# A change to a kernel

A Trainium2 kernel in Tile. Each change is traced through the code before it is run; then its result is given, and at the end why.

## The inputs

From the reference program:

~~~python
D_MODEL = 1024
BATCH = 1
SEQ = 1024
DEPTH = 1
N_HEADS = 8
QK_NOPE_DIM = 64
QK_ROPE_DIM = 32
V_HEAD_DIM = 64
Q_LORA_RANK = 384
KV_LORA_RANK = 256
ROPE_THETA = 10000.0
Q_BLOCK = 128
SSM_CHANNELS = D_MODEL // 2
SSM_GROUP = 16
SSM_GROUPS = SSM_CHANNELS // SSM_GROUP
SSM_STATE = 64
SSM_DIRS = 2
DT_MIN = 1e-3
DT_MAX = 1e-1
FFN_HIDDEN = ((8 * D_MODEL // 3 + 255) // 256) * 256
N_BRANCHES = 2
EPS = 1e-6
SPLITS = [Q_LORA_RANK, Q_LORA_RANK + KV_LORA_RANK, Q_LORA_RANK + KV_LORA_RANK + QK_ROPE_DIM, Q_LORA_RANK + KV_LORA_RANK + QK_ROPE_DIM + SSM_CHANNELS]
IN_COLS = Q_LORA_RANK + KV_LORA_RANK + QK_ROPE_DIM + SSM_CHANNELS + N_BRANCHES * D_MODEL
kernel_name = 'hybrid_mla_s5_sandwich_adaln_block'
_first_inputs = setup_inputs
_narrow_inputs = setup_inputs
~~~

The reference program's inputs, by name, type and shape:

~~~text
x: float32 [1, 1024, 1024]
c: float32 [1, 1024]
positions: int32 [1, 1024]
w_ada: float32 [1, 1024, 6144]
b_ada: float32 [1, 6144]
g_pre_mix: float32 [1, 1024]
g_post_mix: float32 [1, 1024]
g_pre_ffn: float32 [1, 1024]
g_post_ffn: float32 [1, 1024]
w_in: float32 [1, 1024, 3232]
g_q_norm: float32 [1, 384]
g_kv_norm: float32 [1, 256]
w_uq: float32 [1, 384, 768]
w_uk: float32 [1, 256, 512]
w_uv: float32 [1, 256, 512]
w_attn_out: float32 [1, 512, 1024]
ssm_lambda_re: float32 [1, 2, 32, 64]
ssm_lambda_im: float32 [1, 2, 32, 64]
ssm_log_dt: float32 [1, 2, 32]
ssm_b_re: float32 [1, 2, 32, 64, 16]
ssm_b_im: float32 [1, 2, 32, 64, 16]
ssm_c_re: float32 [1, 2, 32, 16, 64]
ssm_c_im: float32 [1, 2, 32, 16, 64]
ssm_d: float32 [1, 512]
w_glu: float32 [1, 512, 2048]
w_mix_out: float32 [1, 1024, 1024]
w_ffn_in: float32 [1, 1024, 5632]
w_ffn_out: float32 [1, 2816, 1024]
~~~

## The kernel

This version passes the check below. Parts that the changes do not touch are left out, as marked.

~~~python
import math
from contextlib import ExitStack
import numpy as np
import concourse.bass as bass
import concourse.tile as tile
from concourse import mybir
F32 = mybir.dt.float32
F32R = mybir.dt.float32r
I32 = mybir.dt.int32
AF = mybir.ActivationFunctionType
ALU = mybir.AluOpType
PSUM = bass.MemoryType.PSUM
DRAM = bass.MemoryType.DRAM
P = 128
S = 1024
D = 1024
KD = D // P
HF = 512
NH = 8
EPS = 1e-6
SCALE = (64 + 32) ** -0.5
MAGIC = 12582912.0
TWO_PI = 2.0 * math.pi
PI_F = 3.1415925
NJ = 8
NG = 32
GB = 4
NBLK = NG // GB
FGROUPS = [4, 4, 4, 4, 3, 3]
KEEP0, ADA0, ADAN = 2, 18, 2
def _split_const(v, bits):
    m, e = math.frexp(v)
    hi = math.ldexp(math.floor(m * (1 << bits)), e - bits)
    return hi, v - hi
# ... lines 35 to 37 left out
LN2_HI, LN2_LO = 0.693359375, -2.12194440e-4
class Ops:
    def __init__(self, nc, eng=None):
        self.nc = nc
        self.eng = eng or nc.vector
    def tt(self, o, a, b, op):
        return self.eng.tensor_tensor(o, a, b, op=op)
    def ts(self, o, a, s1, op0, s2=None, op1=None):
        if s2 is None:
            return self.nc.vector.tensor_scalar(o, a, s1, None, op0=op0)
        return self.nc.vector.tensor_scalar(o, a, s1, s2, op0=op0, op1=op1)
    def stt(self, o, a, s, b, op0, op1):
        return self.nc.vector.scalar_tensor_tensor(o, a, s, b, op0=op0, op1=op1)
    def cmul(self, ore, oim, are, aim, bre, bim, t1, t2, t3, t4, conj_b=False):
        tt = self.tt
        tt(t1, are, bre, ALU.mult)
        tt(t2, aim, bim, ALU.mult)
        tt(t3, are, bim, ALU.mult)
        tt(t4, aim, bre, ALU.mult)
        if conj_b:
            tt(ore, t1, t2, ALU.add)
            tt(oim, t4, t3, ALU.subtract)
        else:
            tt(ore, t1, t2, ALU.subtract)
            tt(oim, t4, t3, ALU.add)
def _body(tc, a, out, tap=lambda *x: None):
    nc = tc.nc
    V, A_, PE, G, SY = nc.vector, nc.scalar, nc.tensor, nc.gpsimd, nc.sync
    ops = Ops(nc)
    tt, ts, stt, cmul = ops.tt, ops.ts, ops.stt, ops.cmul
    pops = Ops(nc, nc.gpsimd)
    es = ExitStack()
    def pool(name, bufs=1, space=None, side=None, stack=None):
        kw = {}
        if space is not None:
            kw["space"] = space
        if side is not None:
            kw["side"] = side
        return (stack or es).enter_context(tc.tile_pool(name=name, bufs=bufs, **kw))
    dram = pool("dram", space=DRAM)
    const = pool("const")
    udram = dram.tile([NJ, 512, P], F32, name="udram")
    ydram = dram.tile([P, NG * P], F32, name="ydram")
    kdram = dram.tile([NG, 16, 240], F32, name="kdram")
    pdram = dram.tile([6, P, S], F32, name="pdram")
    gdram = dram.tile([16, P, S], F32, name="gdram")
    rdram = dram.tile([2, 16, S], F32, name="rdram")
    cst = const.tile([P, 147], F32, name="cst")
# ... lines 86 to 91 left out
    ones = const.tile([P, P], F32, name="ones")
    V.memset(ones, 1.0)
    hpi = const.tile([P, 1], F32, name="hpi")
    V.memset(hpi, math.pi / 2)
    vecs = const.tile([P, 85], F32, name="vecs")
# ... lines 97 to 99 left out
    g_pre2, g_post2 = vecs[:, 64:72], vecs[:, 72:80]
    g_q, g_kv = vecs[:, 80:83], vecs[:, 83:85]
    ada = const.tile([P, 48], F32, name="ada")
    sil = const.tile([P, D], F32, name="sil")
    pending = []
    def later(dst, src):
        pending.append((dst, src))
    def flush():
        while pending:
            A_.dma_start(*pending.pop(0))
    class WStream:
        def __init__(self, wp, tiles, cap, bufs, tag="w"):
            self.wp, self.tiles, self.cap, self.bufs, self.tag = wp, tiles, cap, bufs, tag
            self.raw, self.spl, self.keep = {}, {}, {}
            self.nd = self.ns = self.ng = 0
        def _new(self, kind, dt, b):
            return self.wp.tile([P, self.cap], dt, name=self.tag + kind, tag=self.tag + kind, bufs=b)
        def load(self, n=1):
            for _ in range(n):
                if self.nd < len(self.tiles):
                    src, w = self.tiles[self.nd]
                    t = self._new("raw", F32, self.bufs[0])[:, 0:w]
                    SY.dma_start(t, src)
                    self.raw[self.nd] = t
                    self.nd += 1
        def split(self, n=1):
            for _ in range(n):
                if self.ns < len(self.tiles):
                    if self.nd <= self.ns:
                        self.load()
                    i = self.ns
                    w = self.tiles[i][1]
                    t = self.raw.pop(i)
                    if i in self.keep:
                        hi, lo = (self.keep[i].tile([P, w], F32R, name=f"{self.tag}{n}{i}") for n in ("hi", "lo"))
                    else:
                        hi = self._new("hi", F32R, self.bufs[1])[:, 0:w]
                        lo = self._new("lo", F32R, self.bufs[1])[:, 0:w]
                    A_.copy(hi, t)
                    tt(lo, t, hi.bitcast(F32), ALU.subtract)
                    self.spl[i] = (hi, lo)
                    self.ns += 1
        def get(self, ahead=1, more=2):
            i = self.ng
            self.ng += 1
            if self.ns <= i + ahead:
                self.split(i + ahead + 1 - self.ns)
            self.load(max(0, self.ns + more - self.nd))
            return self.spl.pop(i)
    def mm3(ps, w, rhi, rlo, k, first, last):
        whi, wlo = w
        c = slice(k * P, (k + 1) * P)
        PE.matmul(ps, whi[:, c], rhi, start=first, stop=False)
        PE.matmul(ps, whi[:, c], rlo, start=False, stop=False)
        PE.matmul(ps, wlo[:, c], rhi, start=False, stop=last)
    def reduce_angle(q, x):
        for sc in (8192.0, 1.0):
            ts(q, x, 1.0 / (TWO_PI * sc), ALU.mult)
            ts(q, q, MAGIC, ALU.add)
            ts(q, q, MAGIC, ALU.subtract)
            for cc in (C1, C2, C3):
                stt(x, q, -cc * sc, x, ALU.mult, ALU.add)
        ts(x, x, PI_F, ALU.min, -PI_F, ALU.max)
    def sincos(x, q, s, c):
        A_.activation(s, x, AF.Sin)
        A_.activation(q, x, AF.Abs)
        A_.activation(c, q, AF.Sin, scale=-1.0, bias=hpi)
    def exp_acc(pl, o, x, n):
        k = pl.tile([P, n], F32, name="ex_k", tag="ex_k")
        r = pl.tile([P, n], F32, name="ex_r", tag="ex_r")
        q = pl.tile([P, n], F32, name="ex_q", tag="ex_q")
        ki = pl.tile([P, n], I32, name="ex_i", tag="ex_i")
# ... lines 172 to 183 left out
        tt(o, q, ki.bitcast(F32), ALU.mult)
    def norm_sums(ps, src, first=True, last=True):
        w = src.shape[1] // P
        for j in range(w):
            PE.matmul(ps[:, j:j + 1], src[:, j * P:(j + 1) * P], ones[:, 0:1], start=first and j == 0,
                      stop=last and j == w - 1)
    def norm_rstd(ps, n, w):
        q, y, t = (const.tile([P, NJ], F32, name=f"nq{i}", tag=f"nq{i}", bufs=2)[:, 0:w] for i in range(3))
        ts(q, ps[:, 0:w], 1.0 / n, ALU.mult, EPS, ALU.add)
        V.tensor_copy(t, q.bitcast(I32))
        ts(t, t, -0.5, ALU.mult, 1597463007.0, ALU.add)
        V.tensor_copy(y.bitcast(I32), t)
        for _ in range(3):
            tt(t, y, y, ALU.mult)
            tt(t, t, q, ALU.mult)
            ts(t, t, -0.5, ALU.mult, 1.5, ALU.add)
            tt(y, y, t, ALU.mult)
        return y
    def norm_spread(ps, y, d):
        w = y.shape[1]
        tt(d.rearrange("p (j c) -> p j c", c=P), ident.unsqueeze(1).to_broadcast([P, w, P]),
           y.unsqueeze(2).to_broadcast([P, w, P]), ALU.mult)
        PE.matmul(ps, ones, d, start=True, stop=True)
# ... lines 207 to 211 left out
    hhi = hp.tile([P, KD, S], F32R, name="hhi")
    hlo = hp.tile([P, KD, S], F32R, name="hlo")
# ... lines 214 to 216 left out
    def ps_mm():
        return psp.tile([P, HF], F32, name="mm", tag="mm")
    def ps_s5():
        return psp.tile([P, HF], F32, name="s5", tag="s5")
    starts = [sum(FGROUPS[:i]) for i in range(len(FGROUPS) + 1)]
    last = len(FGROUPS) - 1
    units = []
    for g, n in enumerate(FGROUPS):
        for hs in ((0,), (1,)) if g in (0, last) else ((0, 1),):
            units += [("in", p, hs) for p in range(starts[g], starts[g + 1])] + [("out", g, hs)]
    def uq_w(i):
        return a["wuq"][i], 3 * P
    def glu_w(m):
        return [(a["wglu"][2 * m + i], 4 * P) for i in range(2)]
    wl = [(a["win"][i], KD * P) for i in range(26)]
    wl += [uq_w(i) for i in range(4)] + [(a["wuk"][i], 2 * P) for i in range(4)] + [(a["wuv"], 2 * HF)]
    wl += glu_w(0) + [uq_w(4), uq_w(6)] + glu_w(1) + [uq_w(5), uq_w(7)]
    for m in range(2, KD):
        wl += glu_w(m)
    wl += [(a["wao"][m], KD * P) for m in range(4)]
    mix0 = len(wl)
    wl += [(a["wmix"][m], KD * P) for m in range(KD)] + [(a["wmix"][m], KD * P) for m in range(KEEP0)]
    for kind, i, hs in units:
        if kind == "in":
            wl += [(a["wfi"][2 * i], KD * P), (a["wfi"][2 * i + 1], KD * P)]
        else:
            wl += [(a["wfo"][m, :, starts[i] * P:starts[i + 1] * P], FGROUPS[i] * P) for m in range(KD)]
    win = WStream(wp, wl, D, (2, 3))
    tw_r = s5c.tile([P, NG, NJ], F32, name="tw_r")
    tw_i = s5c.tile([P, NG, NJ], F32, name="tw_i")
    tm_r = s5c.tile([P, NG, NJ], F32, name="tm_r")
    tm_i = s5c.tile([P, NG, NJ], F32, name="tm_i")
    ea_r = s5c.tile([P, NG, 8], F32, name="ea_r")
    ea_i = s5c.tile([P, NG, 8], F32, name="ea_i")
    eb_r = s5c.tile([P, NG, 16], F32, name="eb_r")
    eb_i = s5c.tile([P, NG, 16], F32, name="eb_i")
    r8 = s5c.tile([P, NG], F32, name="r8")
    fk_r = s5c.tile([P, NG], F32, name="fk_r")
    fk_i = s5c.tile([P, NG], F32, name="fk_i")
    dd = s5c.tile([P, NBLK, 16], F32, name="dd")
    def s5_tables(tp, sp):
        N = NG
        def new(nm, shape=None):
            return tp.tile(shape or [P, N], F32, name=nm)
# ... lines 261 to 288 left out
        tt(fi, u1, den, ALU.mult)
        def cm(o, x, y, conj_b=False):
            pops.cmul(o[0], o[1], x[0], x[1], y[0], y[1], u1, u2, u3, u4, conj_b)
        def pair(nm):
            return new(nm + "r"), new(nm + "i")
        a2, a4, e2, e4, e8, om, fm = (pair(n) for n in ("a2", "a4", "e2", "e4", "e8", "om", "fm"))
# ... lines 295 to 314 left out
        def bc(z, n):
            return z.unsqueeze(1).to_broadcast([P, n, N])
# ... lines 317 to 326 left out
        def bg(z, n):
            return z.unsqueeze(2).to_broadcast([P, N, n])
        big = [new(f"wb{i}", [P, N, 8]) for i in range(4)]
        G.tensor_scalar(e8[1], e8[1], sgn_dir, None, op0=ALU.mult)
# ... lines 331 to 343 left out
    def rope_tables(tp):
        t = tp.tile([P, D], F32, name="nr", tag="nr")
        pi, ang, q, s, c = (t[:, i * P:(i + 1) * P] for i in range(5))
        pi = pi.bitcast(I32)
        SY.dma_start(pi, a["pos"])
        V.tensor_copy(ang, pi)
        ts(ang, ang, invf, ALU.mult)
        reduce_angle(q, ang)
        yield
        sincos(ang, q, s, c)
        for i, x in enumerate((c, s)):
            A_.dma_start(rdram[i].rearrange("f (j c) -> j f c", c=P), x)
    def ada_tile(pl, i):
        t = pl.tile([P, D], F32, name="wada", tag="wada", bufs=5)
        SY.dma_start(t, a["wada"][i])
        return t
    def ada_reduce(pl, t, i):
        V.scalar_tensor_tensor(t, t, 1.0, sil, op0=ALU.mult, op1=ALU.mult, accum_out=ada[:, i:i + 1])
        tt(ada[:, i:i + 1], ada[:, i:i + 1], b_ada[:, i:i + 1], ALU.add)
    with ExitStack() as p0:
        xp = pool("xp", stack=p0)
        x2 = pool("x2", bufs=1, stack=p0)
        tp = pool("s5t", stack=p0)
        SY.dma_start(sil, a["c"].partition_broadcast(P))
        sp = tp.tile([P, 96], F32, name="sp")
        SY.dma_start(sp, a["s5a"])
        SY.dma_start(dd, a["s5d"])
        xT = xp.tile([P, KD, S], F32, name="xT")
        for k in range(KD):
            SY.dma_start(xT[:, k, :], a["xT"][k])
        rs = xp.tile([P, S], F32, name="rs")
        pr = ps_s5()
        for k in range(KD):
            sq = x2.tile([P, S], F32, name="sq", tag="wada", bufs=5)
# ... lines 378 to 386 left out
        gsc = xp.tile([P, KD], F32, name="gsc")
        def cond(k):
            t8, t0 = nxt.pop(0)
            ada_reduce(x2, t8, 8 + k)
            ada_reduce(x2, t0, k)
            stt(gsc[:, k:k + 1], ada[:, 8 + k:9 + k], 1.0, g_pre[:, k:k + 1], ALU.add, ALU.mult)
        uw = []
        for k in range(2):
            uw.append(win.get(0, 0))
            cond(k)
            if k == 0:
                win.load(1)
            nxt.append((ada_tile(x2, 10 + k), ada_tile(x2, 2 + k)))
            if k == 0:
                win.load(1)
        uw.append(win.get(0, 0))
        win.load(1)
        rc = norm_rstd(pr, D, NJ)
        for h in range(2):
            ps = ps_s5()
            norm_spread(ps, rc[:, 4 * h:4 * h + 4], x2.tile([P, HF], F32, name="dg", tag="dg", bufs=2))
            A_.copy(rs[:, h * HF:(h + 1) * HF], ps)
        win.keep[3] = x2
        uw.append(win.get(0, 0))
        ups = [[f() for _ in range(2)] for f in (ps_mm, ps_mm, ps_s5, ps_s5)]
        def h_prep(k):
            tt(xT[:, k, :], xT[:, k, :], rs, ALU.mult)
            A_.activation(xT[:, k, :], xT[:, k, :], AF.Identity, scale=gsc[:, k:k + 1], bias=ada[:, k:k + 1])
            A_.copy(hhi[:, k, :], xT[:, k, :])
        h_prep(0)
        for k in range(KD):
            if k + 1 < KD:
# ... lines 419 to 421 left out
                if k + 4 < KD:
                    nxt.append((ada_tile(x2, 12 + k), ada_tile(x2, 4 + k)))
            if k == 4 or k == 5:
                win.load(1)
            tt(hlo[:, k, :], xT[:, k, :], hhi[:, k, :].bitcast(F32), ALU.subtract)
# ... lines 427 to 436 left out
    def u_out(m, ps):
        for h in range(2):
            t = ev.tile([P, HF], F32, name="ev", tag="ev")
            A_.copy(t, ps[h])
            A_.dma_start(udram[4 * h:4 * h + 4, m * P:(m + 1) * P, :].rearrange("j q c -> q j c"),
                         t.rearrange("q (j c) -> q j c", c=P))
    st = {}
    def s5_load(b):
        if b < NBLK:
            t = s5b.tile([P, 256], F32, name="sbp", tag="sbp", bufs=3)
            SY.dma_start(t, a["s5b"][:, b, :])
            st[b] = dict(sb=t)
    def tmp(shape, tag):
        t = s5b.tile([P, 512], F32, name=tag, tag=tag)
        return t.rearrange("p (a b c) -> p a b c", b=shape[0], c=shape[1]) if shape else t
    def pw_b(t, b):
        return t[:, b * GB:(b + 1) * GB, :].unsqueeze(3).to_broadcast([P, GB, NJ, 16])
    def par_b(t, i):
        return t[:, i * 64:(i + 1) * 64].rearrange("p (g h) -> p g h", h=16)
    def b4(z):
        return z.unsqueeze(2).to_broadcast([P, GB, NJ, 16])
    def s5_A(b):
# ... lines 459 to 463 left out
        er = s5b.tile([P, GB, P], F32, name="er", tag="er", bufs=2)
        ei = s5b.tile([P, GB, P], F32, name="ei", tag="ei", bufs=2)
        tm = [tmp((8, 16), f"t{i}") for i in range(4)]
        gs = slice(b * GB, (b + 1) * GB)
        def ea(t):
            return t[:, gs, :].unsqueeze(3).to_broadcast([P, GB, 8, 16])
        def eb(t):
            return t[:, gs, :].unsqueeze(2).to_broadcast([P, GB, 8, 16])
# ... lines 472 to 474 left out
    def s5_T(b):
        q = st[b]
        w = []
        for i, v in enumerate(q["v"]):
# ... lines 479 to 481 left out
            t = s5b.tile([P, 514], F32, name=f"w{i}", tag=f"w{i}")[:, 0:512]
# ... lines 483 to 485 left out
        u = s5b.tile([P, 512], F32, name="u", tag="u", bufs=3)
        SY.dma_start(u, udram.rearrange("j (h g) c -> (j h) (g c)", g=NG)[:, b * 512:(b + 1) * 512])
        q["u"] = u
        r = s5b.tile([P, GB, P], F32, name="r", tag="r")
# ... lines 490 to 494 left out
    def s5_X(b):
        q = st[b]
        q["x"] = []
        for i in range(2):
            ps = ps_s5()
            for g in range(GB):
                c = slice(g * P, (g + 1) * P)
                PE.matmul(ps[:, c], q["w"][i][:, c], q["u"][:, c], start=True, stop=True)
            q["x"].append(ps)
    def s5_S(b):
        q = st[b]
        er, ei = (t.rearrange("p g c -> p (g c)") for t in q["e"])
        z = [s5b.tile([P, 512], F32, name=f"z{i}", tag=f"z{i}") for i in range(2)]
# ... lines 508 to 511 left out
        for i in range(2):
            t = s5b.tile([P, 514], F32, name=f"s{i}", tag=f"w{i}")
# ... lines 514 to 519 left out
        g = [s5b.tile([P, 512], F32, name=f"g{i}", tag=f"g{i}", bufs=2) for i in range(2)]
# ... lines 521 to 523 left out
    def s5_M(b):
        q = st[b]
        tm = [tmp((NJ, 16), f"t{i}") for i in range(4)]
        mr = s5b.tile([P, GB, NJ, 16], F32, name="mr", tag="mr")
        mi = s5b.tile([P, GB, NJ, 16], F32, name="mi", tag="mi")
# ... lines 529 to 539 left out
        bp = [s5b.tile([P, GB + 1, 16], F32, name=f"bp{i}", tag=f"bp{i}") for i in range(2)]
        for t in bp:
            V.memset(t[:, GB, :], 0.0)
        tm = [s5b.tile([P, GB, 16], F32, name=f"tb{i}", tag=f"tb{i}") for i in range(4)]
        def fb(t):
            return t[:, gs].unsqueeze(2).to_broadcast([P, GB, 16])
        cmul(bp[0][:, 0:GB, :], bp[1][:, 0:GB, :], fb(fk_r), fb(fk_i), par_b(q["sb"], 0), par_b(q["sb"], 1), *tm)
        q["bp"] = bp
    def s5_K(b):
        q = st[b]
        pf, pb = ps_s5(), ps_s5()
        for d, ps in enumerate((pf, pb)):
# ... lines 552 to 557 left out
        kk = s5b.tile([P, 240], F32, name="kk", tag="kk")
# ... lines 559 to 564 left out
        tz = s5b.tile([P, GB, P], F32, name="tz", tag="tz")
# ... lines 566 to 569 left out
    def s5_O(b):
        q = st.pop(b)
        ps = ps_s5()
        for g in range(GB):
            c = slice(g * P, (g + 1) * P)
            for i in range(2):
                PE.matmul(ps[:, c], q["m"][i][:, g].rearrange("p j h -> p (j h)"), q["g"][i][:, c],
                          start=(i == 0), stop=False)
            PE.matmul(ps[:, c], q["t"][:, g, :], q["u"][:, c], start=False, stop=True)
        y = ev.tile([P, HF], F32, name="ev", tag="ev")
        A_.copy(y, ps)
        A_.dma_start(ydram[:, b * 512:(b + 1) * 512], y)
# ... lines 582 to 612 left out
    def s5_next():
        next(s5, None)
# ... lines 615 to 635 left out
    for i in range(4, 10):
        def done(ps, i=i):
            for h in range(2):
                t = ev.tile([P, HF], F32, name="ev", tag="ev")
                A_.copy(t, ps[h])
                A_.dma_start(pdram[i - 4, :, h * HF:(h + 1) * HF], t)
# ... lines 642 to 644 left out
    halves = [slice(0, HF), slice(HF, S)]
    def nr_tile():
        return nr.tile([P, S], F32, name="nr", tag="nr")
    def lat_norm(rows, gcol, hi, lo, al, mk_ps, more=()):
        nk = len(rows)
        raw = []
# ... lines 651 to 667 left out
        rc = norm_rstd(sums, nk * P, NJ)
        rs = []
# ... lines 670 to 682 left out
    qhi, qlo = ([qnp.tile([P, S], F32R, name=f"q{n}{k}") for k in range(3)] for n in ("hi", "lo"))
    tags = {f"n{i}": f"t{i}" for i in range(4)}
    def q_scratch(n):
        if n in tags:
            return tmp(None, tags[n])
        return s5b.tile([P, GB, P], F32, name=n, tag=n, bufs=2).rearrange("p g c -> p (g c)")
# ... lines 689 to 691 left out
    def ada_load(n, pl, tag, bufs=None):
        for _ in range(min(n, len(ada_rest))):
            i = ada_rest.pop(0)
            t = pl.tile([P, D], F32, name=tag, tag=tag, bufs=bufs)
            G.dma_start(t, a["wada"][i])
            ada_live.append((t, i))
    def ada_do():
        while ada_live:
            ada_reduce(None, *ada_live.pop(0))
    tap("@gates", None)
    for i in range(10, 26):
        def done(ps, i=i):
            for h in range(2):
                t = ev.tile([P, HF], F32, name="ev", tag="ev")
                A_.activation(t, ps[h], AF.Sigmoid)
                A_.dma_start(gdram[i - 10, :, h * HF:(h + 1) * HF], t)
# ... lines 708 to 714 left out
    for _ in s5:
        pass
    for _ in q_norm:
# ... lines 718 to 725 left out
    vhi = vp.tile([P, NJ, 4, 130], F32R, name="vhi")
    vlo = vp.tile([P, NJ, 4, 130], F32R, name="vlo")
# ... lines 728 to 732 left out
    csb = [rp.tile([P, S], F32, name=f"cs{i}") for i in range(2)]
    G.memset(vhi[:, :, :, 64:66].bitcast(F32), 1.0)
    G.memset(vlo[:, :, :, 64:66].bitcast(F32), 0.0)
    qkd = {n: dram.tile([2, 512 if n != "qr" else 256, S], F32, name=n + "d") for n in ("qn", "kn", "qr")}
    krd = dram.tile([2, 32, S], F32, name="krd")
    mbd = dram.tile([KD, P, S], F32, name="mbd")
    def dense_tile(kk, hi_in, lo_in):
        w = win.get()
        pss = []
        for h, c in enumerate(halves):
            ps = (ps_mm, ps_s5)[h]()
            for k in range(kk):
                mm3(ps, w, hi_in[k][:, c], lo_in[k][:, c], k, k == 0, k == kk - 1)
            pss.append(ps)
        return pss
    def split_store(src, scale, c, dst):
        flush()
        hi = sg.tile([P, HF], F32R, name="sghi", tag="sghi")
        lo = sg.tile([P, HF], F32R, name="sglo", tag="sglo")
        A_.activation(hi, src, AF.Copy, scale=scale)
        stt(lo, src, scale, hi.bitcast(F32), ALU.mult, ALU.subtract)
        for i, x in enumerate((hi, lo)):
            later(dst[i][:, c], x.bitcast(F32))
    kvhi, kvlo = ([kvp.tile([P, S], F32R, name=f"kv{n}{k}") for k in range(2)] for n in ("hi", "lo"))
    scr_t = {}
    def scratch(n):
        tag, c = (("gb", 0), ("gb", 1), ("sgm", 0), ("sgm", 1))[int(n[1])]
        if tag not in scr_t:
            scr_t[tag] = gp.tile([P, S], F32, name=tag, tag=tag)
        return scr_t[tag][:, halves[c]]
    kv_norm = lat_norm((3, 4), g_kv, kvhi, kvlo, scratch, ps_mm)
    yhi = [yp.tile([P, S], F32R, name=f"yhi{k}") for k in range(4)]
    ylo = [yp.tile([P, S], F32R, name=f"ylo{k}") for k in range(4)]
# ... lines 766 to 779 left out
    def k_rope():
# ... lines 781 to 783 left out
        kr = rp.tile([P, S], F32, name="kr", tag="qra", bufs=2)
# ... lines 785 to 787 left out
        kt = rp.tile([P, S], F32, name="kt", tag="qrb")[0:32]
# ... lines 789 to 792 left out
        krh = rp.tile([P, S], F32R, name="krh", tag="qra", bufs=2)[0:32]
# ... lines 794 to 797 left out
    def uq_nope(i):
        pss = dense_tile(3, qhi, qlo)
        for c, ps in zip(halves, pss):
            split_store(ps, SCALE, c, [qkd["qn"][e, i * P:(i + 1) * P, :] for e in range(2)])
    def uq_rope(i):
        t = rp.tile([P, S], F32, name="qra", tag="qra", bufs=2)
        u = rp.tile([P, S], F32, name="qrb", tag="qrb")
        for c, ps in zip(halves, dense_tile(3, qhi, qlo)):
            tt(t[:, c], ps, csb[0][:, c], ALU.mult)
        for c, ps in zip(halves, dense_tile(3, qhi, qlo)):
            tt(u[:, c], ps, csb[1][:, c], ALU.mult)
            tt(t[:, c], t[:, c], u[:, c], ALU.add)
            split_store(t[:, c], SCALE, c, [qkd["qr"][e, i * P:(i + 1) * P, :] for e in range(2)])
    def uk_tile(m):
        pss = dense_tile(2, kvhi, kvlo)
        for c, ps in zip(halves, pss):
            split_store(ps, 1.0, c, [qkd["kn"][e, m * P:(m + 1) * P, :] for e in range(2)])
    def uv_tiles():
        whi, wlo = win.get()
# ... lines 817 to 830 left out
    def gb_load(m):
        if m < KD:
            gbs[m] = gp.tile([P, S], F32, name="gb", tag="gb")
            later(gbs[m], gdram[m])
    def glu(m):
# ... lines 836 to 841 left out
        sgm = gp.tile([P, S], F32, name="sgm", tag="sgm")
# ... lines 843 to 857 left out
    for _ in kv_norm:
# ... lines 859 to 866 left out
    for _ in ych:
        pass
    tap("@glu", None)
    for _ in krope:
# ... lines 871 to 878 left out
    NQK = 3
    qk_es = ExitStack()
    qkp = pool("qk", stack=qk_es)
    qt = {n: [qkp.tile([P, S], F32R, name=f"{n}{b}") for b in range(NQK)] for n in ("qhi", "qlo", "khi", "klo")}
# ... lines 883 to 886 left out
    def load_qk(h):
        b = h % NQK
        for i in range(2):
            for n, src in ((("khi", "klo")[i], "kn"), (("qhi", "qlo")[i], "qn")):
                SY.dma_start(qt[n][b][0:64].bitcast(F32), qkd[src][i, 64 * h:64 * h + 64, :])
            SY.dma_start(qt[("qhi", "qlo")[i]][b][64:96].bitcast(F32), qkd["qr"][i, 32 * h:32 * h + 32, :])
    mxd = dram.tile([NH, S], F32, name="mxd")
    mcol = {}
    def max_tile(h, t, pieces):
        b = h % NQK
        if t == 0:
            mcol[h] = const.tile([P, NJ, 2], F32, name="mcol", tag="mcol", bufs=2)
        for j in range(2):
            PE.matmul(pieces[j], qt["qhi"][b][0:96, t * P:(t + 1) * P], qt["khi"][b][0:96, halves[j]],
                      start=True, stop=True)
    def max_row(h, ps):
        PE.transpose(ps[0:NJ, 0:P], mcol.pop(h)[:, :, 0], ident)
        row = const.tile([NJ, P], F32R, name="mrow", tag="mrow", bufs=2)
        A_.activation(row, ps[0:NJ, 0:P], AF.Copy, scale=-1.0)
        SY.dma_start(mxd[h].rearrange("(t c) -> t c", c=P), row.bitcast(F32))
        SY.dma_start(qt["qhi"][h % NQK][96:97].bitcast(F32), mxd[h:h + 1, :])
    def max0_step(t):
        pc = ps_mm(), ps_s5()
        max_tile(0, t, pc)
        for j in range(2):
            V.reduce_max(mcol[0][:, t, j:j + 1], pc[j], axis=mybir.AxisListType.X)
# ... lines 913 to 932 left out
    ohi = [op.tile([P, S], F32R, name=f"ohi{k}") for k in range(4)]
    olo = [op.tile([P, S], F32R, name=f"olo{k}") for k in range(4)]
    ap = pool("att", bufs=2, stack=at_es)
    psat = pool("psatt", bufs=1, space=PSUM, stack=pa_es)
    sd = dram.tile([2, NH, S], F32, name="sd")
    oraw = {}
    def mx_ps():
        return psat.tile([P, S], F32, name="mx", tag="mx")
    def scores(h, kt):
        ps = psat.tile([P, S], F32, name="sc", tag="sc", bufs=2)
# ... lines 943 to 948 left out
        p = ap.tile([P, S], F32, name="p", tag="p")
        hi = ap.tile([P, S], F32R, name="phi", tag="phi", bufs=3)
# ... lines 951 to 953 left out
    def p_low(p, hi):
        lo = ap.tile([P, S], F32R, name="plo", tag="plo", bufs=3)
        tt(lo, p, hi.bitcast(F32), ALU.subtract)
        return hi, lo
    pv_ps = {}
    def pv(h, kt, p):
        e, q = h % 2, h // 2
        hi, lo = p
        if kt == 0:
            pv_ps[h] = psat.tile([P, S], F32, name="pv", tag="pv")
        ps = pv_ps[h]
# ... lines 965 to 969 left out
        if kt == NJ - 1:
            pv_ps.pop(h)
            t = ap.tile([P, S], F32, name="oraw", tag="oraw", bufs=3)
# ... lines 973 to 979 left out
    def norm_a(q):
        rc = ap.tile([P, 16], F32, name="rc", tag="rc")
        SY.dma_start(rc, sd[0, 2 * q:2 * q + 2, :].rearrange("a (p n) -> (a p) n", n=16))
        rcp[q] = rc
    def norm_b(q):
        rc = rcp.pop(q)
        V.reciprocal(rc, rc)
        SY.dma_start(sd[1, 2 * q:2 * q + 2, :].rearrange("a (p n) -> (a p) n", n=16), rc)
        rb = ap.tile([P, S], F32, name="rb", tag="rb", bufs=1)
        for e in range(2):
            SY.dma_start(rb[64 * e:64 * e + 64], sd[1, 2 * q + e, :].partition_broadcast(64))
        rcp[q] = rb
    def norm_c(q):
        rb = rcp.pop(q)
        for e in range(2):
            r = slice(64 * e, 64 * e + 64)
            tt(rb[r], rb[r], oraw.pop(2 * q + e)[r], ALU.mult)
        A_.copy(ohi[q], rb)
        tt(olo[q], rb, ohi[q].bitcast(F32), ALU.subtract)
# ... lines 999 to 1001 left out
    LAG = 2
    LEAD = NJ + 3
# ... lines 1004 to 1036 left out
    def ps_b():
        return psb.tile([P, HF], F32, name="mm", tag="mm")
    def big(dt):
        return mha.tile([P, KD, HF], dt, name="mh", tag="mh")
    tap("@ao", None)
    mxt = [(big(F32R), big(F32R)) for _ in range(2)]
    with ExitStack() as m_es:
        mp = pool("mp", bufs=2, stack=m_es)
        gm = {}
        def gm_load(m):
            if m < KD:
                gm[m] = [mp.tile([P, S], F32, name=n, tag=n) for n in ("ga", "mb")]
                later(gm[m][0], gdram[KD + m])
                later(gm[m][1], mbd[m])
        def ao_mm(ps, w, m, h, ks):
            o = m % 2 * 4
            for k in ks:
                c = slice((o + k) * P, (o + k + 1) * P)
                for wi, x in ((0, ohi), (0, olo), (1, ohi)):
                    PE.matmul(ps, w[wi][:, c], x[k][:, halves[h]], start=(k == 0 and x is ohi and wi == 0),
                              stop=(k == 3 and wi == 1))
        def ao_out(ps, m, h):
            c = halves[h]
            ga, mb = gm[m]
            t = mp.tile([P, HF], F32, name="t", tag="t")
            hi, lo = mxt[h]
            tt(t, ps, ga[:, c], ALU.mult)
            tt(t, t, mb[:, c], ALU.add)
            A_.copy(hi[:, m, :], t)
            tt(lo[:, m, :], t, hi[:, m, :].bitcast(F32), ALU.subtract)
# ... lines 1067 to 1091 left out
    def row_big():
        return mhb.tile([P, KD, HF], F32, name="mr", tag="mr")
    c2_es = ExitStack()
    c2 = pool("c2", bufs=2, stack=c2_es)
    x1d = dram.tile([KD, P, S], F32, name="x1d")
    gg1 = const.tile([P, KD], F32, name="gg1")
    gs2 = const.tile([P, KD], F32, name="gs2")
    gg2 = const.tile([P, KD], F32, name="gg2")
    sh2 = ada[:, 24:32]
    tt(gg1, ada[:, 16:24], g_post, ALU.mult)
    stt(gs2, ada[:, 32:40], 1.0, g_pre2, ALU.add, ALU.mult)
    h2t = {}
    def half_tile(pl, nm, bufs=None):
        return pl.tile([P, HF], F32, name=nm, tag=nm, bufs=bufs or 2)
    def add_square(pl, acc, first, src):
        if first:
            A_.activation(acc, src, AF.Square)
            return
        q = half_tile(pl, "sq")
        A_.activation(q, src, AF.Square)
        tt(acc, acc, q, ALU.add)
    def col_rstd(pl, acc, o):
        ps = ps_b()
        norm_sums(ps, acc)
        rc = norm_rstd(ps, D, 4)
        yield
        ps = ps_b()
        norm_spread(ps, rc, half_tile(pl, "ht"))
        A_.copy(o, ps)
        yield
    def mix_tile(m, h, mo, acc, first):
        w = kept.pop(m) if h and m in kept else win.get()
        if not h and m >= KEEP0:
            kept[m] = w
        ps = ps_b()
        hi, lo = mxt[h]
        for k in range(KD):
            mm3(ps, w, hi[:, k, :], lo[:, k, :], k, k == 0, k == KD - 1)
        A_.copy(mo[:, m, :], ps)
        add_square(c2, acc, first, ps)
    def chain(h, mo, acc):
        c = halves[h]
        hi, lo = h2t[h] = big(F32R), big(F32R)
        rs = half_tile(c2, "rs", 1)
        xs = {}
        def load(m):
            if m < KD:
                xs[m] = half_tile(c2, "xk", 2)
                A_.dma_start(xs[m], a["xT"][m][:, c])
        for m in range(2):
            load(m)
        yield from col_rstd(c2, acc, rs)
        acc2 = half_tile(c2, "acc2", 1)
        for m in range(KD):
            r = mo[:, m, :]
            tt(r, r, rs, ALU.mult)
            stt(r, r, gg1[:, m:m + 1], xs.pop(m), ALU.mult, ALU.add)
            add_square(c2, acc2, m == 0, r)
            load(m + 2)
            A_.dma_start(x1d[m][:, c], r)
            if m % 2:
                yield
        rs2 = half_tile(c2, "rs", 1)
        yield from col_rstd(c2, acc2, rs2)
        for m in range(KD):
            t = half_tile(c2, "ht")
            tt(t, mo[:, m, :], rs2, ALU.mult)
            A_.activation(t, t, AF.Identity, scale=gs2[:, m:m + 1], bias=sh2[:, m:m + 1])
            A_.copy(hi[:, m, :], t)
            tt(lo[:, m, :], t, hi[:, m, :].bitcast(F32), ALU.subtract)
            if m % 2:
                yield
    tap("@mix", None)
    mos = [row_big() for _ in range(2)]
    accs = [half_tile(c2, f"acc{h}", 1) for h in range(2)]
    kept = {}
    with ExitStack() as k_es:
        kp = pool("kp", side="right", stack=k_es)
        for m in range(KEEP0, KD):
            win.keep[mix0 + m] = kp
        for m in range(KD):
            mix_tile(m, 0, mos[0], accs[0], m == 0)
        ch0 = chain(0, mos[0], accs[0])
        for i, m in enumerate((*range(KEEP0, KD), *range(KEEP0))):
            mix_tile(m, 1, mos[1], accs[1], i == 0)
            next(ch0, None)
            if i > 3:
                next(ch0, None)
        for _ in ch0:
            pass
    ch1 = chain(1, mos[1], accs[1])
    ff_es = ExitStack()
    fp = pool("fp", stack=ff_es)
    ft = {}
    def ffn_in(p, hs):
        wg, wu = win.get(), win.get()
        if p not in ft:
            ft[p] = tuple(fp.tile([P, S], F32R, name=n, tag=n, bufs=5) for n in ("fhi", "flo"))
        for h in hs:
            c = halves[h]
            pg, pu = ps_b(), ps_b()
            hi, lo = h2t[h]
            for w, ps in ((wg, pg), (wu, pu)):
                for k in range(KD):
                    mm3(ps, w, hi[:, k, :], lo[:, k, :], k, k == 0, k == KD - 1)
            t = fp.tile([P, HF], F32, name="silu", tag="silu", bufs=2)
            A_.activation(t, pg, AF.Silu)
            tt(t, pu, t, ALU.mult)
            fh, fl = ft[p]
            A_.copy(fh[:, c], t)
            tt(fl[:, c], t, fh[:, c].bitcast(F32), ALU.subtract)
    def ffn_out(g, m, hs):
        w = win.get()
        n = FGROUPS[g]
        for h in hs:
            c = halves[h]
            ps = ps_b()
            for k in range(n):
                fh, fl = ft[starts[g] + k]
                mm3(ps, w, fh[:, c], fl[:, c], k, k == 0, k == n - 1)
            r = facc[h][:, m, :]
            if g == 0:
                A_.copy(r, ps)
            else:
                tt(r, ps, r, ALU.add)
    def final(h, acc):
        c = halves[h]
        xs = {}
        def load(m):
            if m < KD:
                xs[m] = half_tile(c2, "xk", 2)
                (SY if h else A_).dma_start(xs[m], x1d[m][:, c])
        for m in range(2):
            load(m)
        rs = half_tile(c2, "rs", 1)
        yield from col_rstd(c2, acc, rs)
        for m in range(KD):
            r = facc[h][:, m, :]
            tt(r, r, rs, ALU.mult)
            stt(r, r, gg2[:, m:m + 1], xs.pop(m), ALU.mult, ALU.add)
            load(m + 2)
            (SY if h else A_).dma_start(out[m][:, c], r)
            if m % 2:
                yield
    tap("@ffn", None)
    facc = {}
    facs = [half_tile(c2, f"acc{h}", 1) for h in range(2)]
    fin = iter(())
    for u, (kind, i, hs) in enumerate(units):
        if u >= 10:
            ada_do()
            ada_load(1, fp, "wada", 2)
        if kind == "in":
            ffn_in(i, hs)
            if i < starts[1]:
                for _ in range(4):
                    next(ch1, None)
        else:
            if i == 0:
                for h in hs:
                    facc[h] = row_big()
            for m in range(KD):
                ffn_out(i, m, hs)
                if i == last:
                    add_square(c2, facs[hs[0]], m == 0, facc[hs[0]][:, m, :])
        if i >= starts[last] and hs == (1,):
            next(fin, None)
        if kind == "out" and i == last:
            for _ in fin:
                pass
            if hs == (0,):
                tt(gg2, ada[:, 40:48], g_post2, ALU.mult)
            fin = final(hs[0], facs[hs[0]])
    for _ in fin:
        pass
# ... lines 1267 to 1273 left out
def _prep(inp):
    def get(n):
        return np.asarray(inp[n])
    def wt(w, k, m):
        return w.reshape(k, P, m, P).transpose(2, 1, 0, 3).reshape(m, P, k * P)
    r = {}
    x = get("x")[0]
    r["xT"] = x.reshape(P, NJ, D).transpose(2, 1, 0).reshape(KD, P, S)
    r["c"] = get("c")[0]
    pos = get("positions")[0].reshape(P, NJ).T
# ... lines 1284 to 1302 left out
    fh = 22 * P
# ... lines 1304 to 1306 left out
    def col(v):
        return v.reshape(-1, P).T
    r["vecs"] = np.concatenate([col(get(n)[0]) for n in (
        "b_ada", "g_pre_mix", "g_post_mix", "g_pre_ffn", "g_post_ffn", "g_q_norm", "g_kv_norm")], axis=1)
    def dp(v):
        return v.transpose(0, 2, 1).reshape(P, NG)
# ... lines 1313 to 1329 left out
def kernel(**inputs):
# ... lines 1331 to 1334 left out
    args = {
        n: nc.dram_tensor("in_" + n, v.shape, mybir.dt.from_np(v.dtype), kind="ExternalInput").ap()
        for n, v in arrays.items()
    }
    out = nc.dram_tensor("out_xt", (KD, P, S), F32, kind="ExternalOutput").ap()
# ... lines 1340 to 1346 left out
~~~

## The check

Each version is built for the chip and then run in the instruction-level simulator with its race detector on. The run must end, and the outputs must be finite and agree with the reference within bounds. A version can fail by a data race, a semaphore race, a deadlock, NaN or inf, wrong values, a read of memory that it has not written, or a refusal by the build. The simulator fills memory that was never written with NaN and refuses most reads of bytes that still belong to an earlier tile. Tile gives a tile its slot at its first write; tiles of one tag take their slots in the order in which the code first writes them, while other ready work may be reordered; a deadlock over slots is found when the kernel is built.

## Change 1, to the kernel above

~~~diff
--- before.py
+++ after.py
@@ -28,6 +28,7 @@
 NBLK = NG // GB
 FGROUPS = [4, 4, 4, 4, 3, 3]
 KEEP0, ADA0, ADAN = 2, 18, 2
+PACE0, PACE1 = (2, 1), (3, 2)
 def _split_const(v, bits):
     m, e = math.frexp(v)
     hi = math.ldexp(math.floor(m * (1 << bits)), e - bits)
@@ -131,7 +132,7 @@
                     w = self.tiles[i][1]
                     t = self.raw.pop(i)
                     if i in self.keep:
-                        hi, lo = (self.keep[i].tile([P, w], F32R, name=f"{self.tag}{n}{i}") for n in ("hi", "lo"))
+                        hi, lo = self.keep[i]()
                     else:
                         hi = self._new("hi", F32R, self.bufs[1])[:, 0:w]
                         lo = self._new("lo", F32R, self.bufs[1])[:, 0:w]
@@ -239,7 +240,7 @@
     for kind, i, hs in units:
         if kind == "in":
             wl += [(a["wfi"][2 * i], KD * P), (a["wfi"][2 * i + 1], KD * P)]
-        else:
+        elif i < last or hs == (0,):
             wl += [(a["wfo"][m, :, starts[i] * P:starts[i + 1] * P], FGROUPS[i] * P) for m in range(KD)]
     win = WStream(wp, wl, D, (2, 3))
     tw_r = s5c.tile([P, NG, NJ], F32, name="tw_r")
@@ -406,7 +407,7 @@
             ps = ps_s5()
             norm_spread(ps, rc[:, 4 * h:4 * h + 4], x2.tile([P, HF], F32, name="dg", tag="dg", bufs=2))
             A_.copy(rs[:, h * HF:(h + 1) * HF], ps)
-        win.keep[3] = x2
+        win.keep[3] = lambda: [x2.tile([P, D], F32R, name=n) for n in ("w3hi", "w3lo")]
         uw.append(win.get(0, 0))
         ups = [[f() for _ in range(2)] for f in (ps_mm, ps_mm, ps_s5, ps_s5)]
         def h_prep(k):
@@ -1101,35 +1102,63 @@
     tt(gg1, ada[:, 16:24], g_post, ALU.mult)
     stt(gs2, ada[:, 32:40], 1.0, g_pre2, ALU.add, ALU.mult)
     h2t = {}
-    def half_tile(pl, nm, bufs=None):
-        return pl.tile([P, HF], F32, name=nm, tag=nm, bufs=bufs or 2)
-    def add_square(pl, acc, first, src):
-        if first:
-            A_.activation(acc, src, AF.Square)
-            return
-        q = half_tile(pl, "sq")
-        A_.activation(q, src, AF.Square)
-        tt(acc, acc, q, ALU.add)
-    def col_rstd(pl, acc, o):
+    backlog = []
+    def tick():
+        flush()
+        while backlog:
+            try:
+                next(backlog[0])
+                return
+            except StopIteration:
+                backlog.pop(0)
+    def drain():
+        while backlog:
+            tick()
+        flush()
+    def prod(ps, w, hi, lo, n):
+        for k in range(n):
+            mm3(ps, w, hi(k), lo(k), k, k == 0, k == n - 1)
+            if k % 2:
+                tick()
+    def half_tile(pl, nm, bufs=None, n=HF):
+        return pl.tile([P, n], F32, name=nm, tag=nm, bufs=bufs or 2)
+    class Squares:
+        def __init__(self, pl, acc):
+            self.pl, self.acc, self.q, self.first = pl, acc, None, True
+        def add(self, src):
+            if self.first:
+                A_.activation(self.acc, src, AF.Square)
+                self.first = False
+                return
+            q = half_tile(self.pl, "sq", n=src.shape[1])
+            A_.activation(q, src, AF.Square)
+            self.end()
+            self.q = q
+        def end(self):
+            if self.q is not None:
+                tt(self.acc, self.acc, self.q, ALU.add)
+                self.q = None
+    def col_rstd(sq, scr):
+        sq.end()
+        yield
         ps = ps_b()
-        norm_sums(ps, acc)
-        rc = norm_rstd(ps, D, 4)
-        yield
-        ps = ps_b()
-        norm_spread(ps, rc, half_tile(pl, "ht"))
-        A_.copy(o, ps)
-        yield
-    def mix_tile(m, h, mo, acc, first):
+        norm_sums(ps, sq.acc)
+        rc = norm_rstd(ps, D, sq.acc.shape[1] // P)
+        yield
+        yield
+        ps = ps_b()[:, 0:sq.acc.shape[1]]
+        norm_spread(ps, rc, scr[:, 0:sq.acc.shape[1]])
+        return ps
+    def mix_tile(m, h, mo, sq):
         w = kept.pop(m) if h and m in kept else win.get()
         if not h and m >= KEEP0:
             kept[m] = w
         ps = ps_b()
         hi, lo = mxt[h]
-        for k in range(KD):
-            mm3(ps, w, hi[:, k, :], lo[:, k, :], k, k == 0, k == KD - 1)
+        prod(ps, w, lambda k: hi[:, k, :], lambda k: lo[:, k, :], KD)
         A_.copy(mo[:, m, :], ps)
-        add_square(c2, acc, first, ps)
-    def chain(h, mo, acc):
+        sq.add(ps)
+    def chain(h, mo, sq, n1, n2):
         c = halves[h]
         hi, lo = h2t[h] = big(F32R), big(F32R)
         rs = half_tile(c2, "rs", 1)
@@ -1137,52 +1166,58 @@
         def load(m):
             if m < KD:
                 xs[m] = half_tile(c2, "xk", 2)
-                A_.dma_start(xs[m], a["xT"][m][:, c])
+                later(xs[m], a["xT"][m][:, c])
         for m in range(2):
             load(m)
-        yield from col_rstd(c2, acc, rs)
-        acc2 = half_tile(c2, "acc2", 1)
+        ps = yield from col_rstd(sq, rs)
+        A_.copy(rs, ps)
+        yield
+        sq2 = Squares(c2, half_tile(c2, "acc2", 1))
         for m in range(KD):
             r = mo[:, m, :]
             tt(r, r, rs, ALU.mult)
             stt(r, r, gg1[:, m:m + 1], xs.pop(m), ALU.mult, ALU.add)
-            add_square(c2, acc2, m == 0, r)
+            sq2.add(r)
+            later(x1d[m][:, c], r)
+            for _ in range(n1):
+                yield
             load(m + 2)
-            A_.dma_start(x1d[m][:, c], r)
-            if m % 2:
-                yield
         rs2 = half_tile(c2, "rs", 1)
-        yield from col_rstd(c2, acc2, rs2)
+        ps = yield from col_rstd(sq2, rs2)
+        A_.copy(rs2, ps)
+        yield
+        def low(m, t):
+            stt(lo[:, m, :], t, sh2[:, m:m + 1], hi[:, m, :].bitcast(F32), ALU.add, ALU.subtract)
+        prev = None
         for m in range(KD):
             t = half_tile(c2, "ht")
-            tt(t, mo[:, m, :], rs2, ALU.mult)
-            A_.activation(t, t, AF.Identity, scale=gs2[:, m:m + 1], bias=sh2[:, m:m + 1])
-            A_.copy(hi[:, m, :], t)
-            tt(lo[:, m, :], t, hi[:, m, :].bitcast(F32), ALU.subtract)
-            if m % 2:
+            stt(t, mo[:, m, :], gs2[:, m:m + 1], rs2, ALU.mult, ALU.mult)
+            A_.activation(hi[:, m, :], t, AF.Identity, bias=sh2[:, m:m + 1])
+            if prev:
+                low(*prev)
+            prev = m, t
+            for _ in range(n2):
                 yield
+        low(*prev)
     tap("@mix", None)
     mos = [row_big() for _ in range(2)]
-    accs = [half_tile(c2, f"acc{h}", 1) for h in range(2)]
+    sqs = [Squares(c2, half_tile(c2, f"acc{h}", 1)) for h in range(2)]
     kept = {}
     with ExitStack() as k_es:
         kp = pool("kp", side="right", stack=k_es)
         for m in range(KEEP0, KD):
-            win.keep[mix0 + m] = kp
+            win.keep[mix0 + m] = lambda m=m: [kp.tile([P, D], F32R, name=f"kp{n}{m}") for n in ("hi", "lo")]
         for m in range(KD):
-            mix_tile(m, 0, mos[0], accs[0], m == 0)
-        ch0 = chain(0, mos[0], accs[0])
-        for i, m in enumerate((*range(KEEP0, KD), *range(KEEP0))):
-            mix_tile(m, 1, mos[1], accs[1], i == 0)
-            next(ch0, None)
-            if i > 3:
-                next(ch0, None)
-        for _ in ch0:
-            pass
-    ch1 = chain(1, mos[1], accs[1])
+            mix_tile(m, 0, mos[0], sqs[0])
+        backlog.append(chain(0, mos[0], sqs[0], *PACE0))
+        for m in (*range(KEEP0, KD), *range(KEEP0)):
+            mix_tile(m, 1, mos[1], sqs[1])
+        drain()
+    backlog.append(chain(1, mos[1], sqs[1], *PACE1))
     ff_es = ExitStack()
     fp = pool("fp", stack=ff_es)
     ft = {}
+    facc = {}
     def ffn_in(p, hs):
         wg, wu = win.get(), win.get()
         if p not in ft:
@@ -1192,78 +1227,87 @@
             pg, pu = ps_b(), ps_b()
             hi, lo = h2t[h]
             for w, ps in ((wg, pg), (wu, pu)):
-                for k in range(KD):
-                    mm3(ps, w, hi[:, k, :], lo[:, k, :], k, k == 0, k == KD - 1)
+                prod(ps, w, lambda k: hi[:, k, :], lambda k: lo[:, k, :], KD)
             t = fp.tile([P, HF], F32, name="silu", tag="silu", bufs=2)
             A_.activation(t, pg, AF.Silu)
             tt(t, pu, t, ALU.mult)
             fh, fl = ft[p]
             A_.copy(fh[:, c], t)
             tt(fl[:, c], t, fh[:, c].bitcast(F32), ALU.subtract)
-    def ffn_out(g, m, hs):
-        w = win.get()
-        n = FGROUPS[g]
-        for h in hs:
-            c = halves[h]
-            ps = ps_b()
-            for k in range(n):
-                fh, fl = ft[starts[g] + k]
-                mm3(ps, w, fh[:, c], fl[:, c], k, k == 0, k == n - 1)
-            r = facc[h][:, m, :]
-            if g == 0:
-                A_.copy(r, ps)
-            else:
-                tt(r, ps, r, ALU.add)
-    def final(h, acc):
-        c = halves[h]
+    def ffn_out(g, m, h, w, c0=0, n=HF):
+        ps = ps_b()[:, 0:n]
+        tiles = ft_group[g]
+        c = slice(h * HF + c0, h * HF + c0 + n)
+        prod(ps, w, lambda k: tiles[k][0][:, c], lambda k: tiles[k][1][:, c], FGROUPS[g])
+        r = facc[h][:, m, c0:c0 + n]
+        if g == 0:
+            A_.copy(r, ps)
+        else:
+            tt(r, ps, r, ALU.add)
+        return r
+    def final(h, c0, n, sq, rs):
+        c = slice(h * HF + c0, h * HF + c0 + n)
         xs = {}
         def load(m):
             if m < KD:
-                xs[m] = half_tile(c2, "xk", 2)
-                (SY if h else A_).dma_start(xs[m], x1d[m][:, c])
+                xs[m] = half_tile(c2, "xk", 2)[:, 0:n]
+                later(xs[m], x1d[m][:, c])
         for m in range(2):
             load(m)
-        rs = half_tile(c2, "rs", 1)
-        yield from col_rstd(c2, acc, rs)
+        ps = yield from col_rstd(sq, rs)
+        if rs is not None and h == 0:
+            A_.copy(rs, ps)
+            ps = rs
+        yield
         for m in range(KD):
-            r = facc[h][:, m, :]
-            tt(r, r, rs, ALU.mult)
-            stt(r, r, gg2[:, m:m + 1], xs.pop(m), ALU.mult, ALU.add)
+            r = facc[h][:, m, c0:c0 + n]
+            tt(r, r, ps, ALU.mult)
+            G.tensor_tensor(r, r, xs.pop(m), op=ALU.add) if h else tt(r, r, xs.pop(m), ALU.add)
+            later(out[m][:, c], r)
+            yield
             load(m + 2)
-            (SY if h else A_).dma_start(out[m][:, c], r)
-            if m % 2:
+            if not h:
                 yield
     tap("@ffn", None)
-    facc = {}
-    facs = [half_tile(c2, f"acc{h}", 1) for h in range(2)]
-    fin = iter(())
+    ft_group = {}
+    out_w = {}
+    QF = HF // 2
     for u, (kind, i, hs) in enumerate(units):
+        if hs == (1,) and i == 0:
+            drain()
         if u >= 10:
             ada_do()
             ada_load(1, fp, "wada", 2)
         if kind == "in":
             ffn_in(i, hs)
-            if i < starts[1]:
-                for _ in range(4):
-                    next(ch1, None)
-        else:
-            if i == 0:
+            continue
+        ft_group[i] = [ft[p] for p in range(starts[i], starts[i + 1])]
+        if i == 0:
+            facc[hs[0]] = row_big()
+        if i < last:
+            for m in range(KD):
+                w = win.get()
                 for h in hs:
-                    facc[h] = row_big()
+                    ffn_out(i, m, h, w)
+            continue
+        if hs == (0,):
+            tt(gg2, ada[:, 40:48], g_post2, ALU.mult)
+            whi, wlo = big(F32R), big(F32R)
             for m in range(KD):
-                ffn_out(i, m, hs)
-                if i == last:
-                    add_square(c2, facs[hs[0]], m == 0, facc[hs[0]][:, m, :])
-        if i >= starts[last] and hs == (1,):
-            next(fin, None)
-        if kind == "out" and i == last:
-            for _ in fin:
-                pass
-            if hs == (0,):
-                tt(gg2, ada[:, 40:48], g_post2, ALU.mult)
-            fin = final(hs[0], facs[hs[0]])
-    for _ in fin:
-        pass
+                win.keep[win.ng + m] = lambda m=m: [x[:, m, 0:FGROUPS[last] * P] for x in (whi, wlo)]
+        drain()
+        for c0, n in ((0, HF),) if hs == (0,) else ((0, QF), (QF, QF)):
+            h = hs[0]
+            sq = Squares(c2, half_tile(c2, "acc0" if h == 0 else "acc1", 1)[:, 0:n])
+            for m in range(KD):
+                if h == 0:
+                    out_w[m] = win.get()
+                r = ffn_out(i, m, h, out_w[m], c0, n)
+                sq.add(r)
+                A_.activation(r, r, AF.Copy, scale=gg2[:, m:m + 1])
+            drain()
+            backlog.append(final(h, c0, n, sq, half_tile(c2, "rs", 1)))
+    drain()
     ff_es.close()
     c2_es.close()
     pb_es.close()
~~~

### Trace

**Step 1. Hunks in order.**
- `PACE0, PACE1`: yields per loop trip in `chain`.
- `split`: `self.keep[i]()` returns the pair; `keep[3]` becomes a lambda on `x2`.
- `wl`: the `wfo` tiles of the last group are listed only for `hs == (0,)`.
- `backlog`, `tick`, `drain`, `prod`: generators advance inside matmul groups.
- `Squares`, `col_rstd`: delayed accumulate, tags `sq`, `acc*`, `rs`; the norm result is returned in PSUM.
- `chain`: DMAs through `later`; `hi` comes straight from ACT, `lo` from `stt`.
- Mix: `kp` lambdas, `sqs`.
- `ffn_out`, `final`: column ranges, `gg2` applied by ACT, a GpSimd add for h=1.
- FFN loop: `ft_group`, `out_w`, `whi, wlo` from tag `mh`, two 256-column quarters.

**Step 2. Weight count.** For the last group, `hs == (0,)` gets 8 `wfo` tiles into `out_w[0..7]`. The `hs == (1,)` pass calls no `get`, and `wl` lists none. The `in` units still have 6 tiles per half. Indices stay aligned, and `load` and `split` stop at `len(self.tiles)`.

**Step 3. Are the eight last weights really kept?** Let n be `win.ng` on entering the last `out` with (0,). The preceding call was `get()` for n-1 with `ahead=1`: `split(i + ahead + 1 - self.ns)` brings `ns` to n+1. So n was already split before `win.keep[win.ng + m]` was set. The entry for m=0 is never used, and `out_w[0]` is an ordinary ring tile of tag `whi`/`wlo` kind with 3 slots. Tiles n+1..n+7 land in `whi[:, m, 0:384]`, width 3*128=384, equal to w. `whi[:, 0, :]` is never written and never read, because `out_w[0]` names the ring tile.

**Step 4. Does holding ring tile n to the end deadlock?** After n, the ring users are n+8..n+13 (wg, wu for p=19,20,21 with h=1). Tile n is read again in both quarters, after those. Live: n. Then n+8 and n+9 fill the two other slots, once n-2 and n-1 are released. `wg, wu = win.get(), win.get()` also traces the split of n+10 before the matmuls of n+8. It needs a slot: n is held, so it waits for n+8. The matmuls of n+8 need n+8, `h2t[1]` and a PSUM tile, none of which needs n+10. Slots come from a free pool, so n+10 takes n+8's slot once those matmuls end; n+11 takes n+9's; n+12 and n+13 likewise. The stalled ACT copy does not hold back ready work in the scheduler. If slots rotated strictly instead, n+10 would want n's slot, whose readers need `ft[20]`, which needs n+10: a cycle. With a free pool the third slot is only lost to prefetch. Raw loads (2 buffers) wait on the same splits, with no edge back. This is a risk, closed by allocation from the free pool.

**Step 5. `whi, wlo = big(...)`.** Tag `mh` carried four `mxt` tiles at once, so at least 4 slots. First writes go mxt, `h2t[0]`, `h2t[1]`, then whi/wlo. `h2t[0]` is last read in the (0,) `in` units before this point; `h2t[1]` remains live. Four live tiles fit.

**Step 6. Deferred loads: is `xs[m]` written before it is read?** In `chain`, loads 0 and 1 are pending and `tick` begins with `flush()`, so the yields in `col_rstd` flush them. Load m+2 is queued at the end of trip m; trip m+1 yields at least once, so it is issued before trip m+2. `final` with h=1: load m+2 comes after the yield of trip m, and the yield of trip m+1 flushes it. Last trips load nothing. `xk` has 2 buffers and its older tile has been consumed. Closed.

**Step 7. Deferred stores.** `later(x1d[m][:, c], r)` reads `mo[:, m, :]`; the second phase only reads `mo`, so the value holds. `drain()` ends in `flush()`, and chain 1 is drained at the first unit with `hs == (1,) and i == 0`, before `h2t[1]` is read and long before `x1d` is read. `out` stores are flushed by the final `drain()`.

**Step 8. Small tags.** `sq` has 2 buffers: the new q is written, then `end()` consumes the old one. `ht` has 2: t of trip m is written, then `low(*prev)` frees m-1. Both close. `rs` is used as scratch, read by PE, then `A_.copy(rs, ps)` overwrites it after a tracked read.

**Step 9. `acc1` across the quarters.** It has one buffer. In quarter 2 `prod` with n=3 ticks once per m. At m=0 the first tick only runs `sq.end()` of quarter 1; then the new `acc1` Square is traced before quarter 1's `norm_sums`. The new write waits for `norm_sums`, which needs the old acc and a PSUM tile only. PE can schedule it while the Square waits, so no cycle. The PSUM tile held through `final` is allocated around m=3, with about five more products before the drain; its VectorE readers need nothing from those products.

**Step 10. Mathematics.** In the FFN end, `sq.add(r)` reads unscaled r, then ACT multiplies by `gg2`; `final` does r*rstd + x1, the same as before. `gg2` is now computed at the start of u=32, after that unit's `ada_do()`, which is where all earlier reductions stood before too. In `chain`, t = mo*gs2*rs2, hi = t+sh2, lo = (t+sh2)-hi, matching. For `norm_sums` on a quarter, w=2, and `D` is still the divisor.

**Step 11. Operand legality.** `tt(r, r, ps, ...)` has one PSUM input. The GpSimd add touches `facc` and `xk`, both SBUF. ACT `Copy` with a `[P,1]` scale: the Trainium skill's ScalarE page allows scale as a per-partition pointer. Matmul outputs of 256 or 512 columns fit one bank. A norm matmul traced inside another product's group uses its own `ps_b()` tile, so its start flag clears a different bank.

**Step 12. `facc` and `ft`.** `facc[0]` takes the slot of `mos[0]`, free after chain 0; `facc[1]` is made after chain 1 is drained. Last-group `ft` tiles number 3 of 5 buffers. `ft_group` is set before any `ffn_out`. Space barely changes: the tags in `c2`, `kp` and `x2` keep their sizes.

**Step 13. Weighing.** Left-out lines hold the pools `mha`, `mhb` and `psb`, whose counts are inferred only from their use. The riskiest access is the late second read of `out_w[0]` from the ring, missed by its keep entry; free-pool allocation with two slots left for n+8..n+13 closes it. Next comes the single-buffer `acc1`, closed by the independence of `norm_sums`. The forecast is a pass, with a slot deadlock at build as the main alternative.

Verdict before the run: it passes the check (chance of passing: 69 in 100).

### Result

The version deadlocked.

~~~text
DeadlockException: Deadlock detected!
Tile whi_12219 (needed by I-12221, InstTensorCopy from kernel.py::139) is waiting for a slot of tag 'whi' (without tag= or offset=, a tile's tag is its name) of pool 'w' (bufs=3); all of that tag's slots are held by whi_11994, whi_12191, whi_12213.
Tile wraw_12223 (needed by I-12224, InstDMACopy from kernel.py::123) is waiting for a slot of tag 'wraw' (without tag= or offset=, a tile's tag is its name) of pool 'w' (bufs=2); all of that tag's slots are held by wraw_12195, wraw_12217.
If the tiles on a line above must be live at the same time, raise bufs= for their tag or give some of them another tag.
  line 1384, in kernel: with tile.TileContext(nc) as tc:
~~~

## Trying a fix

Steps 3 and 4 found it and dismissed the cycle: whi_11994 is ring tile n, in `out_w[0]`; whi_12191, whi_12213 and waiting whi_12219 are n+8, n+9 and n+10; wraw_12223 waits behind. Tile n must leave the ring; `whi[:, 0]` is spare. The `acc1` overlap of step 9 is mended too.

~~~diff
--- before.py
+++ after.py
@@ -1299,8 +1299,13 @@
         for c0, n in ((0, HF),) if hs == (0,) else ((0, QF), (QF, QF)):
             h = hs[0]
-            sq = Squares(c2, half_tile(c2, "acc0" if h == 0 else "acc1", 1)[:, 0:n])
+            sq = Squares(c2, half_tile(c2, "acc1" if h and c0 == 0 else "acc0", 1)[:, 0:n])
             for m in range(KD):
                 if h == 0:
                     out_w[m] = win.get()
+                    if m == 0:
+                        w0 = [x[:, 0, 0:FGROUPS[last] * P] for x in (whi, wlo)]
+                        for dst, src in zip(w0, out_w[0]):
+                            A_.copy(dst, src.bitcast(F32))
+                        out_w[0] = w0
                 r = ffn_out(i, m, h, out_w[m], c0, n)
                 sq.add(r)
~~~

Tile n's last ring readers become two copies traced before n+8 is used, so all three slots serve n+8 to n+13 whatever the slot order. The copied values are already rounded to F32R, so a second rounding should change nothing. No space is added: column block 0 was unused, and `acc0` is idle in the second quarter. The left-out pool counts, the long-held PSUM result and any race or value fault hidden behind the deadlock remain the risk. Chance of passing: 77 in 100.

The patched version passed the check.

The run shows that the two edits together pass the check, and of the two only moving tile n out of the ring frees a slot of the tags that the message names; it was not run on a chip. It adds two ScalarE copies before the m=0 product. "Tile n must leave the ring" is too strong, since a fourth slot in `WStream(wp, wl, D, (2, 3))` would also cover the four tiles counted below, space permitting, provided that n+11 can take the slot of n+8 while n is held; that was not run. The `acc1` hunk was not tested alone, and no message named that tag.

## Why change 1 failed

The deciding rule is the message's own: a tile waits while all slots of its tag are held. `get` has `ahead=1`, so the preceding `get` has already split tile n when `win.keep[win.ng + m]` is set. The two `get` calls of `ffn_in` then split one tile beyond the pair in use, which makes four tiles for three slots. Why the matmuls of n+8 did not free its slot is not printed.

Before the change, `ffn_out` called `win.get()` for each tile and used it at once, so no `wfo` tile in the ring was read after the next call.

On a chip. The build stops while the instructions are being ordered, so no program exists and nothing reaches a chip.

The trace in hindsight. Step 4 went wrong. It found the right place, then closed the question with "Slots come from a free pool, so n+10 takes n+8's slot once those matmuls end" and "The stalled ACT copy does not hold back ready work in the scheduler".

A free pool does not settle it: n+10 can take n+8's slot only if the matmuls of n+8 run first. The second sentence was assumed: that ready work may be reordered does not promise that it will pass a stalled split. The printed code gave the count beforehand: `WStream(wp, wl, D, (2, 3))` has three slots, and two `get` calls with one tile ahead use all three, so a fourth long-lived tile leaves none for the lookahead. Step 4 even wrote out the cycle under rotation and set it aside.

Step 3 was correct that the m=0 entry is unused and that tile n stays in the ring; it left the consequence to step 4. Step 13 repeated the closure. The patched version uses the column block that step 3 found unused.

To carry over. When a change holds one tile of a prefetching ring past later `get` calls, count at each lookahead split the pinned tile, the tiles in use and the tile being split against `bufs`, and check that a keep entry is set before the lookahead has already split its tile.
